# A change to a kernel

A Trainium2 kernel in Tile for eight cores. Each change is traced through the code before it is run; then its result is given, and at the end why.

## The inputs

From the reference program:

~~~python
D_MODEL = 1024
BATCH = 1
SEQ = 1024
DEPTH = 1
D_MIX = D_MODEL
A_HEADS = 8
A_HEAD_DIM = 64
D_A = A_HEADS * A_HEAD_DIM
B_GROUPS = 8
B_GROUP_DIM = 64
D_B = B_GROUPS * B_GROUP_DIM
D_IN = 2 * D_A + D_B
CHUNK = 128
N_EXPERTS = 64
TOP_K = 8
N_EXPERT_GROUPS = 8
TOPK_GROUPS = 4
D_EXPERT = 256
D_SHARED = 256
ROUTED_SCALE = 2.5
EXPERT_BLOCK = 128
EPS = 1e-6
kernel_name = "hybrid_sgu_fnet_moe_encoder"
_drawn_inputs = setup_float32
def setup_float32(seed: int = 0) -> dict:
    key = jax.random.key(0)
    ks = jax.random.split(key, 22)
    f32 = jnp.float32
    L = DEPTH
    def nrm(k, shape, scale):
        return jax.random.normal(k, shape, f32) * scale
    return {
        "x": jax.random.normal(ks[0], (BATCH, SEQ, D_MODEL), f32),
        "norm1_g": 1.0 + nrm(ks[1], (L, D_MODEL), 0.01),
        "w_in": nrm(ks[2], (L, D_MODEL, D_IN), D_MODEL ** -0.5),
        "sgu_ln_g": 1.0 + nrm(ks[3], (L, D_A), 0.01),
        "sgu_ln_b": nrm(ks[4], (L, D_A), 0.02),
        "w_spatial": nrm(ks[5], (L, A_HEADS, CHUNK, CHUNK), CHUNK ** -0.5),
        "b_spatial": 1.0 + nrm(ks[6], (L, A_HEADS, CHUNK), 0.01),
        "out_norm_a_g": 1.0 + nrm(ks[7], (L, D_A), 0.01),
        "out_norm_b_g": 1.0 + nrm(ks[8], (L, D_B), 0.01),
        "w_out": nrm(ks[9], (L, D_MIX, D_MODEL), D_MIX ** -0.5),
        "norm2_g": 1.0 + nrm(ks[10], (L, D_MODEL), 0.01),
        "w_router": nrm(ks[11], (L, D_MODEL, N_EXPERTS), D_MODEL ** -0.5),
        "router_bias": nrm(ks[12], (L, N_EXPERTS), 0.01),
        "w_gate": nrm(ks[13], (L, N_EXPERTS, D_MODEL, D_EXPERT), D_MODEL ** -0.5),
        "w_up": nrm(ks[14], (L, N_EXPERTS, D_MODEL, D_EXPERT), D_MODEL ** -0.5),
        "w_down": nrm(ks[15], (L, N_EXPERTS, D_EXPERT, D_MODEL), D_EXPERT ** -0.5),
        "ws_gate": nrm(ks[16], (L, D_MODEL, D_SHARED), D_MODEL ** -0.5),
        "ws_up": nrm(ks[17], (L, D_MODEL, D_SHARED), D_MODEL ** -0.5),
        "ws_down": nrm(ks[18], (L, D_SHARED, D_MODEL), D_SHARED ** -0.5),
        "final_norm_g": 1.0 + nrm(ks[19], (D_MODEL,), 0.01),
    }
def setup_float32(seed=0):
    import zlib
    import numpy as np
    out = dict(_drawn_inputs(seed))
    spreads = {}
    factors = {}
    for name, (base, spread) in spreads.items():
        noise = np.random.default_rng([zlib.crc32(name.encode()), seed]).standard_normal(out[name].shape)
        drawn = base * np.exp(spread * noise) if base else spread * noise
        out[name] = __import__('jax').numpy.asarray(drawn.astype(out[name].dtype))
    for name, factor in factors.items():
        out[name] = (out[name] * factor).astype(out[name].dtype)
    return out
def setup_inputs():
    return {k: jnp.asarray(v).astype(jnp.bfloat16) for k, v in setup_float32(0).items()}
~~~

## The kernel

This version passes the check below.

~~~python
import ml_dtypes
import numpy as np
from concourse import bass, mybir
from concourse.libnrt import PhysicalAddress, get_dma_mask_from_physical, logical_to_physical_core_id
BF = mybir.dt.bfloat16
F16 = mybir.dt.float16
F32 = mybir.dt.float32
I32 = mybir.dt.int32
U32 = mybir.dt.uint32
OP = mybir.AluOpType
AF = mybir.ActivationFunctionType
AX = mybir.AxisListType
ALL = ("core_a", "core_b", "hbm")
G8 = [list(range(8))]
EPS = 1e-6
RT1024 = 1024 ** -0.5
RT512 = 512 ** -0.5
NB = 2
HC = 128
CAP = NB * HC
CC = HC // 16
def input_shard_spec():
    return {
        "x": (None, ALL, None),
        "w_gate": (None, ALL, None, None),
        "w_up": (None, ALL, None, None),
        "w_down": (None, ALL, None, None),
    }
def _tables():
    bf = ml_dtypes.bfloat16
    k = np.arange(1024)
    ang = 2 * np.pi * ((k[:, None] * k[None, :]) % 1024) / 1024.0
    C, S = np.cos(ang) / 16.0, np.sin(ang) / 16.0
    dft = np.zeros((8, 128, 8, 256), np.float32)
    for c in range(8):
        for t in range(8):
            dft[c, :, t, 0:128] = C[t * 128:(t + 1) * 128, c * 128:(c + 1) * 128]
            dft[c, :, t, 128:256] = S[t * 128:(t + 1) * 128, c * 128:(c + 1) * 128]
    d = np.arange(64)
    a64 = 2 * np.pi * ((d[:, None] * d[None, :]) % 64) / 64.0
    cd = np.kron(np.eye(2), np.cos(a64)) / 16.0
    sd = -np.kron(np.eye(2), np.sin(a64)) / 16.0
    i = np.arange(128)
    ident = np.eye(128)
    ones = (i[:, None] // 64 == i[None, :] // 64).astype(np.float32)
    upper = (i[:, None] < i[None, :]) * ones
    rep = (i[:, None] % 16 == i[None, :] % 16).astype(np.float32)
    cst = np.concatenate([ident, cd, sd, upper, ones, rep], axis=1).astype(np.float16)
    sel = np.zeros((8, 512), np.float32)
    for h in range(8):
        sel[h, h * 64:(h + 1) * 64] = 1
    fc = np.zeros((128, 128), np.float32)
    fc[:, 0:16] = np.arange(16)[None, :]
    tri = (np.arange(8)[None, :] < np.arange(8)[:, None]).astype(np.float32)
    fc[:, 16:80] = tri.reshape(1, 64)
    fc[:, 80:88] = i[:, None] + 128 * np.arange(8)[None, :] + 1
    fc[:, 88:96] = (i[:, None] // 16 == np.arange(8)[None, :])
    fc[:, 96] = 1025 + i
    fc[:, 97] = 1153 + i
    fc[:, 98:114] = np.arange(16)[None, :] - 256
    return dft.astype(np.float16), cst, sel.astype(bf), fc
def kernel(tc, ins, outs):
    nc = tc.nc
    dft_np, cst_np, sel_np, fc_np = _tables()
    dft_d = nc.inline_tensor(dft_np, name="dft_tab")
    cst_d = nc.inline_tensor(cst_np, name="cst_tab")
    sel_d = nc.inline_tensor(sel_np, name="sel_tab")
    fc_d = nc.inline_tensor(fc_np, name="fc_tab")
    part = nc.dram_tensor("part", [1280, 1024], BF)
    dall = nc.dram_tensor("dall", [8, 128, 1024], BF)
    pid = nc.sync.partition_id()
    V, S, T, P, SY = nc.vector, nc.scalar, nc.tensor, nc.gpsimd, nc.sync
    with tc.sbuf_pool(name="sb", bufs=1) as sb, tc.sbuf_pool(name="rot", bufs=2) as rot, \
            tc.psum_pool(name="p1", bufs=4) as p1, tc.psum_pool(name="p2", bufs=2) as p2:
        def b1(shape, dtype=F32, name="b1"):
            return p1.tile(shape, dtype, tag="b1", name=name)
        def b2(shape, dtype=F32, name="b2"):
            return p2.tile(shape, dtype, tag="b2", name=name)
        def st(shape, dtype, name):
            return sb.tile(shape, dtype, name=name)
        ph1 = tc.sbuf_pool(name="ph1", bufs=1)
        ph1p = ph1.__enter__()
        def st1(shape, dtype, name):
            return ph1p.tile(shape, dtype, name=name)
        def expert_tiles(e, pool):
            res = []
            for lst, nm, src, shp in ((wg, "wg", "w_gate", [128, 8, 256]), (wu, "wu", "w_up", [128, 8, 256]),
                                      (wd, "wd", "w_down", [128, 2, 1024])):
                t = pool.tile(shp, BF, name="%s%d" % (nm, e))
                lst.append(t)
                res.append((t, src, e))
            return res
        def load_part(p, after=None):
            big(p[0][:], ins[p[1]][0, p[2]].rearrange("(k p) n -> p k n", p=128), after)
        def load_expert(e, pool, after=None):
            for p in expert_tiles(e, pool):
                load_part(p, after)
        e2w, scat, last_y = [], [], [None]
        paced, depth = [], [3]
        def big(out, in_, after=None):
            d = SY.dma_start(out=out, in_=in_)
            if after is not None:
                tc.add_manual_dep(d.ins, after.ins.name,
                                  mybir.DependencyInfo(mybir.DependencyClass.Sync, mybir.DependencyReason.DATA),
                                  reason="let the exchange go first")
            if len(paced) >= depth[0]:
                tc.add_manual_dep(d.ins, paced[-depth[0]].ins.name,
                                  mybir.DependencyInfo(mybir.DependencyClass.Sync, mybir.DependencyReason.DATA),
                                  reason="pace the loads")
            paced.append(d)
        x = st([128, 1024], BF, "x")
        SY.dma_start(out=x[:], in_=ins["x"][0])
        cst = st([128, 768], F16, "cst")
        S.dma_start(out=cst[:], in_=cst_d[:, :])
        vec = st1([24, 128], BF, "vec")
        S.dma_start(out=vec[0:8, :], in_=ins["norm1_g"][0].rearrange("(k p) -> k p", p=128))
        warm = st([128, 1], F32, "warm")
        V.memset(warm[:], 0.25)
        S.activation(warm[:], warm[:], AF.Gelu)
        zero = st([128, 1024], BF, "zero")
        V.memset(zero[:], 0.0)
        wtile = zero[:, 0:512]
        def warm_pe(n):
            pwm = b1([128, 512])
            for i in range(n):
                T.matmul(pwm[:], lhsT=wtile[:, 0:128], rhs=wtile, start=(i == 0), stop=(i == n - 1))
        warm_pe(11)
        win = st1([128, 8, 1536], BF, "win")
        win_v = ins["w_in"][0].rearrange("(k p) n -> p k n", p=128)
        def load_win(c0):
            for k0 in (0, 4):
                big(win[:, k0:k0 + 4, c0:c0 + 512], win_v[:, k0:k0 + 4, c0:c0 + 512])
        load_win(1024)
        SY.dma_start(out=vec[8:16, :], in_=ins["norm2_g"][0].rearrange("(k p) -> k p", p=128))
        SY.dma_start(out=vec[16:20, :], in_=ins["out_norm_a_g"][0].rearrange("(k p) -> k p", p=128))
        SY.dma_start(out=vec[20:24, :], in_=ins["out_norm_b_g"][0].rearrange("(k p) -> k p", p=128))
        load_win(512)
        g2t = st([128, 8], BF, "g2t")
        SY.dma_start(out=g2t[:], in_=ins["norm2_g"][0].rearrange("(p k) -> p k", k=8))
        rows = st1([1, 3072], BF, "rows")
        SY.dma_start(out=rows[:, 2048:2560], in_=ins["sgu_ln_g"][0:1, :])
        SY.dma_start(out=rows[:, 2560:3072], in_=ins["sgu_ln_b"][0:1, :])
        wsp = st1([128, 8, 128], BF, "wsp")
        SY.dma_start(out=wsp[:], in_=ins["w_spatial"][0].rearrange("h (a b) q -> (h a) b q", b=8))
        sel = st1([8, 512], BF, "sel")
        SY.dma_start(out=sel[:], in_=sel_d[:, :])
        bsp = st1([8, 128], BF, "bsp")
        SY.dma_start(out=bsp[:], in_=ins["b_spatial"][0])
        dft = st1([128, 8, 256], F16, "dft")
        big(dft[:], dft_d[bass.ds(pid, 1)].rearrange("o p t f -> (o p) t f"))
        wout = st1([128, 8, 1024], BF, "wout")
        wr = st([128, 8, 64], BF, "wr")
        rb = st([128, 64], BF, "rb")
        fc = st([128, 128], F32, "fc")
        wsgu = st([128, 8, 512], BF, "wsgu")
        wsd = st([128, 2, 1024], BF, "wsd")
        wg, wu, wd = [], [], []
        def load_shared(part_no, after):
            if part_no >= 2:
                f = part_no - 2
                big(wsd[:, f, :], ins["ws_down"][0, f * 128:(f + 1) * 128, :], after)
                return
            v = ins[("ws_gate", "ws_up")[part_no]][0].rearrange("(p k) n -> p k n", k=8)
            for k0 in (0, 4):
                big(wsgu[:, k0:k0 + 4, part_no * 256:part_no * 256 + 256], v[:, k0:k0 + 4, :], after)
        def load_rest(after):
            for k0 in (0, 4):
                big(win[:, k0:k0 + 4, 0:512], win_v[:, k0:k0 + 4, 0:512], after)
            SY.dma_start(out=rows[:, 0:1024], in_=ins["norm2_g"][0:1, :])
            SY.dma_start(out=rows[:, 1024:2048], in_=ins["final_norm_g"][:].unsqueeze(0))
            wout_v = ins["w_out"][0].rearrange("(k p) n -> p k n", p=128)
            for k0 in (0, 2, 4, 6):
                big(wout[:, k0:k0 + 2, :], wout_v[:, k0:k0 + 2, :])
            SY.dma_start(out=wr[:], in_=ins["w_router"][0].rearrange("(p k) n -> p k n", k=8))
            SY.dma_start(out=rb[:], in_=ins["router_bias"][0].partition_broadcast(128))
            SY.dma_start(out=fc[:], in_=fc_d[:, :])
            for e in range(2):
                load_expert(e, sb)
            e2w.extend(expert_tiles(2, sb))
            load_part(e2w[0])
        gub = [[st([128, CAP], F32, "gu%d%d" % (i, j)) for j in range(2)] for i in range(2)]
        for i in range(2):
            for j in range(2):
                P.memset(gub[i][j][:], 0.0)
        ident = cst[:, 0:128]
        cdm, sdm = cst[:, 128:256], cst[:, 256:384]
        upper, ones, repm = cst[:, 384:512], cst[:, 512:640], cst[:, 640:768]
        identf = st([128, 128], F32, "identf")
        P.tensor_copy(identf[:], ident)
        wrf = st([128, 8, 64], F32, "wrf")
        identb = st([128, 128], BF, "identb")
        V.tensor_copy(identb[:], ident)
        mhalf_t = st([128, 1], F32, "mhalf")
        P.memset(mhalf_t[:], -0.5)
        mhalf = mhalf_t[:]
        def rstd_of(mean_sq, name, other=EPS):
            r = st([128, 1], F32, name)
            V.tensor_scalar(r[:], mean_sq, other, None, OP.add)
            P.tensor_tensor(r[:], r[:], mhalf, OP.pow)
            return r
        junk = st([128, 1024], BF, "junk")
        ss1 = st([128, 1], F32, "ss1")
        S.activation(junk[:], x[:], AF.Square, scale=RT1024, accum_out=ss1[:])
        r1 = rstd_of(ss1[:], "r1")
        xs = st1([128, 1024], F16, "xs")
        S.activation(xs[:, 0:512], x[:, 0:512], AF.Copy, scale=r1[:])
        V.tensor_scalar(xs[:, 512:1024], x[:, 512:1024], r1[:], None, OP.mult)
        pv = b1([128, 8], BF)
        T.transpose(pv[:], vec[0:8, :], identb[0:8, 0:8])
        gcol = st([128, 24], F32, "gcol")
        g1t = st([128, 8], F32, "g1t")
        V.tensor_copy(g1t[:], pv[:])
        g1c, g2c, gac, gbc = g1t[:], g2t[:], gcol[:, 16:20], gcol[:, 20:24]
        px = b1([128, 8, 128], F16)
        for k in range(8):
            T.transpose(px[:, k, :], xs[:, k * 128:(k + 1) * 128], ident)
        xT = st1([128, 8, 128], F16, "xT")
        for k0 in (0, 4):
            V.tensor_tensor(xT[:, k0:k0 + 4, :], px[:, k0:k0 + 4, :],
                            g1c[:, k0:k0 + 4].unsqueeze(2).to_broadcast([128, 4, 128]), OP.mult)
        def proj(c0):
            ps = b1([128, 512])
            for k in range(8):
                T.matmul(ps[:], lhsT=xT[:, k, :], rhs=win[:, k, c0:c0 + 512], start=(k == 0), stop=(k == 7))
            return ps
        pz = proj(1024)
        zb = st1([128, 512], F16, "zb")
        S.copy(zb[:, 0:256], pz[:, 0:256])
        zcopy = V.tensor_copy(zb[:, 256:512], pz[:, 256:512])
        load_rest(zcopy)
        zall = st1([128, 8, 512], F16, "zall")
        with tc.collective(replica_groups=G8, shared_outs=[zall[:]], sems=1) as cc:
            (rs,) = cc.sems
            n = cc.remote_dma_broadcast_einops(zall[:], zb[:], remote_sem=rs, repeat="R p f -> S p R f")
            cc.wait_inc(rs, n, acquire=[zall[:]])
        g2r = st([128, 1024], BF, "g2r")
        fg = st([128, 512], BF, "fg")
        lng = st1([128, 512], BF, "lng")
        lnb = st1([128, 512], BF, "lnb")
        oner = st1([1, 128], BF, "oner")
        V.memset(oner[:], 1.0)
        def row_bcast(i):
            dst = (lng[:], lnb[:], g2r[:, 0:512], g2r[:, 512:1024], fg[0:64, :], fg[64:128, :])[i]
            c0 = (2048, 2560, 0, 512, 1024, 1536)[i]
            pr0 = b1([128, 512])
            T.matmul(pr0[:], lhsT=oner[:], rhs=rows[:, c0:c0 + 512], start=True, stop=True)
            S.copy(dst, pr0[:] if i < 4 else pr0[(i - 4) * 64:(i - 3) * 64, :])
        row_bcast(0)
        row_bcast(1)
        pvv = proj(512)
        v = st1([128, 512], F32, "v")
        S.activation(v[:], pvv[:], AF.Gelu)
        wst = st1([128, 8, 128], BF, "wst")
        pw = b1([128, 8, 128], BF)
        for h_ in range(8):
            T.transpose(pw[:, h_, :], wsp[:, h_, :], identb[:])
        V.tensor_copy(wst[:].rearrange("q h (a b) -> q b h a", b=8), pw[:].rearrange("q b (h a) -> q b h a", h=8))
        pv2 = b1([128, 24], BF)
        T.transpose(pv2[:], vec[:], identb[0:24, 0:24])
        V.tensor_copy(gcol[:], pv2[:])
        bst = st([128, 6], F32, "bst")
        V.bn_stats(bst[:], v[:])
        mv = st([128, 2], F32, "mv")
        V.bn_aggr(mv[:], bst[:])
        rv = st([128, 1], F32, "rv")
        V.tensor_scalar(rv[:], mv[:, 1:2], EPS, None, OP.add)
        P.tensor_tensor(rv[:], rv[:], mhalf, OP.pow)
        vn = st1([128, 512], F32, "vn")
        V.scalar_tensor_tensor(vn[:], v[:], mv[:, 0:1], lng[:], OP.subtract, OP.mult)
        vl = st1([128, 512], F16, "vl")
        V.scalar_tensor_tensor(vl[:], vn[:], rv[:], lnb[:], OP.mult, OP.add)
        warm_pe(8)
        ab = st1([128, 4, 256], F16, "ab")
        for j2 in range(2):
            pab = b1([128, 2, 256])
            for jj in range(2):
                j = j2 * 2 + jj
                for t in range(8):
                    T.matmul(pab[:, jj, :], lhsT=zall[:, t, j * 128:(j + 1) * 128], rhs=dft[:, t, :],
                             start=(t == 0), stop=(t == 7))
            if j2 == 0:
                V.tensor_copy(ab[:, 0:2, :], pab[:])
            else:
                S.copy(ab[:, 2:4, :], pab[:])
        pu = proj(0)
        u = st1([128, 512], F16, "u")
        S.activation(u[:], pu[:], AF.Gelu)
        pm = b1([128, 512])
        T.matmul(pm[:], lhsT=bsp[:], rhs=sel[:], start=True, stop=False)
        for h_ in range(8):
            T.matmul(pm[:, h_ * 64:(h_ + 1) * 64], lhsT=wst[:, h_, :], rhs=vl[:, h_ * 64:(h_ + 1) * 64],
                     start=False, stop=(h_ == 7))
        ya = st1([128, 512], F16, "ya")
        V.tensor_tensor(ya[:], pm[:], u[:], OP.mult)
        pya = b1([128, 4, 128], F16)
        for j in range(4):
            T.transpose(pya[:, j, :], ya[:, j * 128:(j + 1) * 128], ident)
        yaT = st1([128, 4, 128], F16, "yaT")
        V.tensor_tensor(yaT[:], pya[:], gac.unsqueeze(2).to_broadcast([128, 4, 128]), OP.mult)
        pyb = b1([128, 4, 128])
        T.matmul(pyb[:], lhsT=cdm, rhs=ab[:, :, 0:128], start=True, stop=False)
        T.matmul(pyb[:], lhsT=sdm, rhs=ab[:, :, 128:256], start=False, stop=True)
        ybT = st1([128, 4, 128], F16, "ybT")
        V.tensor_tensor(ybT[:], pyb[:], gbc.unsqueeze(2).to_broadcast([128, 4, 128]), OP.mult)
        sqb = st1([128, 4, 128], BF, "sqb")
        S.activation(sqb[:], pyb[:], AF.Square, scale=RT512)
        ssa = st([128, 1], F32, "ssa")
        S.activation(junk[:, 0:512], ya[:], AF.Square, scale=RT512, accum_out=ssa[:])
        ra = rstd_of(ssa[:], "ra")
        h = st([128, 1024], F32, "h")
        po = b2([128, 1024])
        for hf in range(2):
            for j in range(4):
                T.matmul(po[:, hf * 512:(hf + 1) * 512], lhsT=yaT[:, j, :],
                         rhs=wout[:, j, hf * 512:(hf + 1) * 512], start=(j == 0), stop=(j == 3))
            sl = slice(hf * 512, (hf + 1) * 512)
            V.scalar_tensor_tensor(h[:, sl], po[:, sl], ra[:], x[:, sl], OP.mult, OP.add)
        one16 = st([128, 1], F16, "one16")
        V.memset(one16[:], 1.0)
        pss = b1([128, 1])
        for j in range(4):
            T.matmul(pss[:], lhsT=sqb[:, j, :], rhs=one16[:], start=(j == 0), stop=(j == 3))
        rbn = rstd_of(pss[:], "rbn")
        po2 = b2([128, 1024])
        for hf in range(2):
            for j in range(4):
                T.matmul(po2[:, hf * 512:(hf + 1) * 512], lhsT=ybT[:, j, :],
                         rhs=wout[:, 4 + j, hf * 512:(hf + 1) * 512], start=(j == 0), stop=(j == 3))
        ss2 = st([128, 2], F32, "ss2")
        for hf in range(2):
            sl = slice(hf * 512, (hf + 1) * 512)
            V.scalar_tensor_tensor(h[:, sl], po2[:, sl], rbn[:], h[:, sl], OP.mult, OP.add)
            S.activation(junk[:, sl], h[:, sl], AF.Square, scale=RT1024, accum_out=ss2[:, hf:hf + 1])
        S.activation(warm[:], ss2[:, 1:2], AF.Sigmoid)
        for i in range(2, 6):
            row_bcast(i)
        P.tensor_copy(wrf[:], wr[:])
        ss2t = st([128, 1], F32, "ss2t")
        V.tensor_scalar(ss2t[:], ss2[:, 0:1], EPS, None, OP.add)
        r2 = rstd_of(ss2[:, 1:2], "r2", ss2t[:])
        ph1.__exit__(None, None, None)
        ph3 = tc.sbuf_pool(name="ph3", bufs=1)
        ph3p = ph3.__enter__()
        rcva = ph3p.tile([128, 8192], BF, name="rcv")
        rcv = [rcva[:, i * 4096:(i + 1) * 4096].rearrange("p (r f) -> p r f", r=8) for i in range(2)]
        xrp_cm = tc.sbuf_pool(name="xrp", bufs=8)
        xrp = xrp_cm.__enter__()
        ph2 = tc.sbuf_pool(name="ph2", bufs=1)
        ph2p = ph2.__enter__()
        hn16 = st([128, 1024], BF, "hn16")
        for hf in range(2):
            sl = slice(hf * 512, (hf + 1) * 512)
            V.scalar_tensor_tensor(hn16[:, sl], h[:, sl], r2[:], g2r[:, sl], OP.mult, OP.mult)
        gall = st([128, 8, 8], F32, "gall")
        cc_cm = tc.collective(replica_groups=G8, shared_outs=[dall[:], gall[:]], sems=2)
        cc = cc_cm.__enter__()
        s0, s1 = cc.sems
        n0 = cc.remote_dma_broadcast_einops(dall[:].rearrange("r p f -> p r f"), hn16[:],
                                            remote_sem=s0, repeat="R p f -> S p R f")
        hnf = st([128, 8, 128], F32, "hnf")
        hnT = st([128, 8, 128], BF, "hnT")
        for hf in range(2):
            ph = b1([128, 4, 128])
            for j in range(4):
                k = hf * 4 + j
                T.transpose(ph[:, j, :], h[:, k:1024:8], identf[:])
            V.tensor_tensor(hnf[:, hf * 4:hf * 4 + 4, :], ph[:],
                            g2c[:, hf * 4:hf * 4 + 4].unsqueeze(2).to_broadcast([128, 4, 128]), OP.mult)
        plg = b1([128, 64])
        for k in range(8):
            T.matmul(plg[:], lhsT=hnf[:, k, :], rhs=wrf[:, k, :], start=(k == 0), stop=(k == 7))
        sc = st([128, 8, 8], F32, "sc")
        S.activation(sc[:].rearrange("p g e -> p (g e)"), plg[:], AF.Sigmoid, scale=r2[:])
        S.activation(warm[:], sc[:, 0, 0:1], AF.Silu)
        bi = st([128, 8, 8], F32, "bi")
        V.tensor_tensor(bi[:].rearrange("p g e -> p (g e)"), sc[:].rearrange("p g e -> p (g e)"), rb[:], OP.add)
        m8 = st([128, 8, 8], F32, "m8")
        for g in range(8):
            V.max(m8[:, g, :], bi[:, g, :])
        gs = st([128, 8], F32, "gs")
        V.tensor_tensor(gs[:], m8[:, :, 0], m8[:, :, 1], OP.add)
        t4 = st([128, 8], F32, "t4")
        V.max(t4[:], gs[:])
        V.memset(t4[:, 4:8], 3e38)
        rg = st([128, 8], F32, "rg")
        V.match_replace(rg[:], t4[:], gs[:], -3e38)
        V.tensor_scalar(rg[:], rg[:], -2e38, -1e30, OP.is_ge, OP.mult)
        mk = st([128, 8, 8], F32, "mk")
        V.tensor_tensor(mk[:], bi[:], rg[:].unsqueeze(2).to_broadcast([128, 8, 8]), OP.add)
        t8 = st([128, 8], F32, "t8")
        V.max(t8[:], mk[:])
        rep = st([128, 8, 8], F32, "rep")
        V.match_replace(rep[:], t8[:], mk[:], -3e38)
        wt = st([128, 64], F32, "wt")
        wsum = st([128, 1], F32, "wsum")
        V.scalar_tensor_tensor(wt[:], rep[:].rearrange("p g e -> p (g e)"), -2e38,
                               sc[:].rearrange("p g e -> p (g e)"), OP.is_lt, OP.mult, accum_out=wsum[:])
        V.reciprocal(wsum[:], wsum[:])
        gates = st([128, 64], F32, "gates")
        gates_i = V.tensor_scalar(gates[:], wt[:], wsum[:], 2.5, OP.mult, OP.mult)
        n1 = cc.remote_dma_broadcast_einops(gall[:], gates[:], remote_sem=s1,
                                            rearrange="R p (S e) -> S p R e")
        cc.wait_inc(s0, n0, acquire=[dall[:]])
        cc.wait_inc(s1, n1, acquire=[gall[:]])
        cc_cm.__exit__(None, None, None)
        part_v = part[:, :].rearrange("(t p) f -> p t f", p=128)
        depth[0] = 2
        load_part(e2w[1], gates_i)
        load_part(e2w[2], gates_i)
        for t0 in (0, 2, 4):
            big(part_v[:, t0:t0 + 2, :], zero[:].unsqueeze(1).to_broadcast([128, 2, 1024]), gates_i)
        msk = st([128, 8, 8], BF, "msk")
        V.tensor_scalar(msk[:], gall[:], 0.0, None, OP.is_gt)
        ppos = b1([128, 8, 8])
        T.matmul(ppos[:], lhsT=upper, rhs=msk[:], start=True, stop=False)
        for t in range(7):
            T.matmul(ppos[:, t + 1:8, :], lhsT=ones,
                     rhs=msk[:, t, :].unsqueeze(1).to_broadcast([128, 7 - t, 8]),
                     start=False, stop=(t == 6))
        pcnt8 = b1([1, NB, 8, 8])
        for b in range(NB):
            T.matmul(pcnt8[:, b], lhsT=ones[:, b * 64:b * 64 + 1], rhs=msk[:], start=True, stop=True)
        pcnt = st([1, NB, 8], F32, "pcnt")
        V.tensor_reduce(pcnt[:], pcnt8[:].rearrange("p b t e -> p b e t"), AX.X, OP.add)
        cnt = st([1, 8], I32, "cnt")
        cntf = st([1, 8], I32, "cntf")
        V.tensor_reduce(cntf[:], pcnt[:].rearrange("p b e -> p e b"), AX.X, OP.max)
        most = st([1, 1], I32, "most")
        V.tensor_reduce(most[:], pcnt[:].rearrange("p b e -> p (b e)"), AX.X, OP.max)
        V.tensor_scalar(cnt[:], cntf[:], 1, HC, OP.max, OP.min)
        posi = st([128, 8, 8], I32, "posi")
        V.scalar_tensor_tensor(posi[:], msk[:], -4096.0, ppos[:], OP.mult, OP.add)
        pr = st([128, 8, 8], I32, "pr")
        pq = st([128, 8, 8], I32, "pq")
        V.tensor_scalar(pq[:], posi[:], 4, None, OP.arith_shift_right)
        V.tensor_scalar(pr[:], posi[:], 15, None, OP.bitwise_and)
        oa = st([128, 8, 8, 16], F16, "oa")
        oq = st([128, 8, 8, CC], F16, "oq")
        ob = st([128, 8, 8, 2, CC], F16, "ob")
        io = fc[:, 0:16]
        io2 = fc[:, 98:98 + CC]
        dm = fc[:, 88:96]
        xm = st([128, NB, 8, 2 * CC], F16, "xm")
        gsl = st([128, NB, 8], F32, "gsl")
        vsl = st([128, NB, 8], F32, "vsl")
        sidx = st([128, NB, 8], U32, "sidx")
        tmp = st([128, 2, NB * 8, CC], F32, "tmp")
        gidx = st([128, NB, 8], U32, "gidx")
        emp = st([128, NB, 8], F32, "emp")
        def behind(d, first):
            tc.add_manual_dep(d.ins, first.ins.name,
                              mybir.DependencyInfo(mybir.DependencyClass.NoSync, mybir.DependencyReason.DATA),
                              reason="the token lists first")
        def dispatch(rnd):
            pqr = pq
            if rnd:
                V.tensor_scalar(pqx[:], pq[:], CC * rnd, None, OP.subtract)
                pqr = pqx
            for t0 in (0, 4):
                ts = slice(t0, t0 + 4)
                bc = [128, 4, 8, 16]
                bq = [128, 4, 8, CC]
                V.tensor_tensor(oq[:, ts, :, :], pqr[:, ts, :].unsqueeze(3).to_broadcast(bq),
                                io2.unsqueeze(1).unsqueeze(1).to_broadcast(bq), OP.is_equal)
                P.tensor_tensor(ob[:, ts, :, 1, :], oq[:, ts, :, :],
                                gall[:, ts, :].unsqueeze(3).to_broadcast(bq), OP.mult)
                o_i = V.tensor_tensor(oa[:, ts, :, :], pr[:, ts, :].unsqueeze(3).to_broadcast(bc),
                                io.unsqueeze(1).unsqueeze(1).to_broadcast(bc), OP.is_equal)
                for t in range(t0, t0 + 4):
                    a_i = S.activation(ob[:, t, :, 0, :], oq[:, t, :, :], AF.Copy, scale=fc[:, 80 + t:81 + t])
            px0 = [b1([128, 8, 2 * CC]) for _ in range(NB)]
            for t in range(8):
                for b in range(NB):
                    half = slice(b * 64, (b + 1) * 64)
                    T.matmul(px0[b][:], lhsT=oa[half, t, :, :].rearrange("p e r -> p (e r)"),
                             rhs=ob[half, t, :, :, :].rearrange("p e a c -> p (e a c)"), start=(t == 0), stop=(t == 7))
            for b in range(NB):
                V.tensor_tensor(xm[:, b], px0[b][:], dm.unsqueeze(2).to_broadcast([128, 8, 2 * CC]), OP.mult)
            pidx = b1([128, NB * 8, 2, CC])
            t_i = T.matmul(pidx[:], lhsT=repm, rhs=xm[:], start=True, stop=True)
            dmb = dm.unsqueeze(1).to_broadcast([128, NB * 8, CC])
            V.tensor_tensor(tmp[:, 0], pidx[:, :, 0, :], dmb, OP.mult)
            V.tensor_reduce(vsl[:].rearrange("p b e -> p (b e)"), tmp[:, 0], AX.X, OP.add)
            g_i = V.tensor_scalar(gidx[:], vsl[:], -1.0, 0.0, OP.add, OP.max)
            behind(V.tensor_tensor(tmp[:, 1], pidx[:, :, 1, :], dmb, OP.mult), g_i)
            V.tensor_reduce(gsl[:].rearrange("p b e -> p (b e)"), tmp[:, 1], AX.X, OP.add)
            for b in range(NB):
                V.tensor_scalar(emp[:, b, :], vsl[:, b, :], 0.0, fc[:, 96 + b:97 + b], OP.is_equal, OP.mult)
            v_i = V.scalar_tensor_tensor(sidx[:], vsl[:], -1.0, emp[:], OP.add, OP.add)
            return t_i, a_i, v_i, o_i
        pqx = st([128, 8, 8], I32, "pqx")
        E = mybir.EngineType
        def load_counts(engines):
            return nc.values_load_multi_w_load_instructions(
                cnt[0:1, :], engines=engines, min_val=1, max_val=HC,
                skip_runtime_bounds_check_because="clamped to 1..HC when written")
        def shapes(eng, e0, base, dim, vals):
            return eng.move_shape([eng.shape_register(base + e0 + i) for i in range(4)],
                                  [((1, vals[e0 + i]), dim) for i in range(4)])
        _, counts_t = load_counts([E.PE])
        shapes(T, 0, 8, (128, 1), counts_t)
        shapes(T, 0, 0, (HC, NB), counts_t)
        t_i, a_i, v_i, o_i = dispatch(0)
        for t0 in (6, 7):
            big(part_v[:, t0, :], zero[:], v_i)
        load_expert(3, ph2p)
        drows = dall[:].rearrange("r p f -> (r p) f")
        xrs, xgs, hTs, halves, last_g = {}, {}, {}, ([], []), []
        def gather(e, behind=None, spare=False):
            for b in range(NB):
                xr = rcva[:, b * 1024:(b + 1) * 1024] if spare else xrp.tile([128, 1024], BF, name="xr")[:]
                g_i = P.indirect_dma_start(
                    out=xr, out_offset=None, in_=drows,
                    in_offset=bass.IndirectOffsetOnAxis(ap=gidx[:, b, e:e + 1], axis=0))
                if behind is not None:
                    tc.add_manual_dep(g_i.ins, behind.ins.name,
                                      mybir.DependencyInfo(mybir.DependencyClass.NoSync, mybir.DependencyReason.DATA),
                                      reason="the scatter goes first")
                last_g.append(g_i)
                xrs[e, b, spare] = xr
        def turn(e, dyn=True):
            xg = rot.tile([128, 8, CAP], BF, name="xg")
            def ts_(ap):
                return ap.shape_from_register(T.shape_register(8 + e)) if dyn else ap
            for b in range(NB):
                xr = xrs.pop((e, b, not dyn))
                pt = b1([128, 8, 128], BF)
                for k in range(8):
                    T.matmul(ts_(pt[:, k, :]), lhsT=xr[:, k * 128:(k + 1) * 128], rhs=ts_(identb[:]),
                             start=True, stop=True, is_transpose=True)
                for eng, copy, k0 in ((V, V.tensor_copy, 0), (S, lambda o, i: S.activation(o, i, AF.Copy), 4)):
                    dst, src = xg[:, k0:k0 + 4, b * 128:(b + 1) * 128], pt[:, k0:k0 + 4, :]
                    if dyn:
                        dst = dst.shape_from_register(eng.shape_register(8 + e))
                        src = src.shape_from_register(eng.shape_register(16 + e))
                    copy(dst, src)
            xgs[e] = xg
        def gate_up(e, dyn=True):
            xg = xgs.pop(e)
            hT = rot.tile([128, 2, CAP], BF, name="hT")
            def ts_(ap):
                return ap.shape_from_register(T.shape_register(e)) if dyn else ap
            def ss_(ap):
                return ap.shape_from_register(S.shape_register(e)) if dyn else ap
            pgu = [b1([128, 2, CAP]) for _ in range(2)]
            for i, (w, fn) in enumerate(((wg, AF.Silu), (wu, AF.Copy))):
                for f in range(2):
                    for k in range(8):
                        T.matmul(ts_(pgu[f][:, i, :]),
                                 lhsT=w[e][:, k, f * 128:(f + 1) * 128],
                                 rhs=ts_(xg[:, k, :]),
                                 start=(k == 0), stop=(k == 7))
                    S.activation(ss_(gub[f][i][:]), ss_(pgu[f][:, i, :]), fn)
                    if i:
                        V.tensor_tensor(hT[:, f, :], gub[f][0][:], gub[f][1][:], OP.mult)
            hTs[e] = hT
        def down(e):
            hT = hTs.pop(e)
            for b in range(NB):
                pd = b2([128, 1024])
                for hf in range(2):
                    for f in range(2):
                        T.matmul(pd[:, hf * 512:(hf + 1) * 512], lhsT=hT[:, f, b * 128:(b + 1) * 128],
                                 rhs=wd[e][:, f, hf * 512:(hf + 1) * 512], start=(f == 0), stop=(f == 1))
                y = rot.tile([128, 1024], BF, name="y", bufs=4)
                S.activation(y[:, 0:512], pd[:, 0:512], AF.Copy, scale=gsl[:, b, e:e + 1])
                V.tensor_scalar(y[:, 512:1024], pd[:, 512:1024], gsl[:, b, e:e + 1], None, OP.mult)
                sca = P.indirect_dma_start(out=part[:, :],
                                           out_offset=bass.IndirectOffsetOnAxis(ap=sidx[:, b, e:e + 1], axis=0),
                                           in_=y[:], in_offset=None, compute_op=OP.add)
                scat.append(sca)
                for other in halves[1 - b]:
                    tc.declare_no_dep(sca.ins, other, reason="the halves hold distinct tokens")
                halves[b].append(sca.ins)
        lds, (most_v,) = nc.values_load_multi_w_load_instructions(
            most[0:1, 0:1], engines=[E.PE, E.Activation, E.DVE, E.Pool], min_val=0, max_val=512)
        lds2, counts = load_counts([E.Activation, E.DVE])
        for ds, order in ((lds, {E.PE: t_i, E.Activation: a_i, E.DVE: v_i}), (lds2, {E.Activation: a_i, E.DVE: o_i})):
            for d in ds:
                if d.ins.engine in order:
                    behind(d, order[d.ins.engine])
        for e0 in (0, 4):
            for eng in (V, S):
                ms = (shapes(eng, e0, 8, (CAP, 4), counts), shapes(eng, e0, 16, (128, 4), counts))
                if e0 and eng is V:
                    for m in ms:
                        behind(m, v_i)
            shapes(S, e0, 0, (HC, NB), counts)
        for m in (shapes(T, 4, 8, (128, 1), counts_t), shapes(T, 4, 0, (HC, NB), counts_t)):
            behind(m, t_i)
        for e in range(4):
            gather(e)
        for e in range(4, 8):
            load_expert(e, ph2p, after=last_g[1])
        with tc.If(most_v > HC):
            _, full = nc.values_load_multi_w_load_instructions(
                cntf[0:1, :], engines=[E.PE, E.Activation, E.DVE, E.Pool], min_val=0, max_val=512)
            for rnd in range(1, 512 // HC):
                with tc.If(most_v > HC * rnd):
                    dispatch(rnd)
                    for e in range(8):
                        with tc.If(full[e] > HC * rnd):
                            gather(e, spare=True)
                            turn(e, dyn=False)
                            gate_up(e, dyn=False)
                            down(e)
            dispatch(0)
        warm_pe(7)
        turn(0)
        gather(4)
        for e in range(8):
            gate_up(e)
            if e + 1 < 8:
                turn(e + 1)
            if e + 5 < 8:
                gather(e + 5)
            down(e)
            if e == 4:
                S.copy(hnT[:], hnf[:])
            if e in (5, 6):
                tick = st([128, 1], F32, f"tick{e}")
                tick_i = P.memset(tick[:], 0.0)
                behind(tick_i, scat[-1])
                if e == 6:
                    depth[0] = 4
                for part_no in ((0,), (1, 2, 3))[e - 5]:
                    load_shared(part_no, tick_i)
        ph2.__exit__(None, None, None)
        tail = tc.sbuf_pool(name="tail", bufs=1)
        tailp = tail.__enter__()
        fall = tailp.tile([128, 2, 8, 512], BF, name="fall")
        cc_cm = tc.collective(replica_groups=G8, shared_outs=rcv + [fall[:]], sems=8)
        cc = cc_cm.__enter__()
        warm_pe(2)
        part_s = part[0:1024, :].rearrange("(s i p) (c f) -> i c p s f", i=2, p=64, c=2)
        quarters = [(i, slice(j * 256, (j + 1) * 256)) for i in range(2) for j in range(2)]
        ns = []
        for q, (i, js) in enumerate(quarters):
            ns.append(cc.remote_dma_broadcast_einops(rcv[i][:, :, js], part_s[i][:, :, :, js], remote_sem=cc.sems[q],
                                                     rearrange="R c p S f -> S (c p) R f"))
            for sca in halves[1 - i]:
                tc.declare_no_dep(cc.last_trigger.ins, sca, reason="the halves hold distinct tokens")
        for q, (i, js) in enumerate(quarters):
            cc.wait_inc(cc.sems[q], ns[q], acquire=[rcv[i][:, :, js]])
        pcs = [[b1([128, 256]) for _ in range(2)] for _ in range(2)]
        def cols(c, j):
            return slice(c * 512 + j * 256, c * 512 + j * 256 + 256)
        def resid(i):
            for j in range(2):
                for c in range(2):
                    T.matmul(pcs[i][j][c * 64:(c + 1) * 64, :], lhsT=identf[:, i * 64:(i + 1) * 64],
                             rhs=h[:, cols(c, j)], start=True, stop=False)
        def warm_b2(n, first=None):
            pwm = b2([128, 512])
            for i in range(n):
                m = T.matmul(pwm[:], lhsT=wtile[:, 0:128], rhs=wtile, start=(i == 0), stop=(i == n - 1))
                if first is not None:
                    behind(m, first)
        pg = b2([128, 2, 256])
        for g in range(2):
            for k in range(8):
                m_i = T.matmul(pg[:, g, :], lhsT=hnT[:, k, :], rhs=wsgu[:, k, g * 256:(g + 1) * 256],
                               start=(k == 0), stop=(k == 7))
            resid(g)
        sg = st([128, 256], F32, "sg")
        S.activation(sg[:], pg[:, 0, :], AF.Silu, scale=r2[:])
        sh = st([128, 256], BF, "sh")
        V.scalar_tensor_tensor(sh[:], pg[:, 1, :], r2[:], sg[:], OP.mult, OP.mult)
        psh = b2([128, 2, 128], BF)
        for f in range(2):
            T.transpose(psh[:, f, :], sh[:, f * 128:(f + 1) * 128], identb[:])
        shT = st([128, 2, 128], BF, "shT")
        V.tensor_copy(shT[:], psh[:])
        warm_b2(1)
        rep64 = st([128, 128], F32, "rep64")
        for c in range(2):
            V.tensor_tensor(rep64[:, c * 64:(c + 1) * 64], identf[:, 0:64], identf[:, 64:128], OP.add)
        def shared_down(i, first=None):
            for f in range(2):
                for j in range(2):
                    for c in range(2):
                        m = T.matmul(pcs[i][j][c * 64:(c + 1) * 64, :], lhsT=shT[:, f, i * 64:(i + 1) * 64],
                                     rhs=wsd[:, f, cols(c, j)], start=False, stop=False)
                        if first is not None:
                            behind(m, first)
            return m
        d_i = shared_down(0)
        ssf = st([128, 2, 2], F32, "ssf")
        rf = st([128, 2], F32, "rf")
        fin = st([128, 2, 512], BF, "fin")
        eps_t = st([128, 1], F32, "eps")
        V.memset(eps_t[:], EPS)
        S.activation(warm[:], shT[:, 0, 0:1], AF.Sqrt, scale=0.0)
        tmp = st([128, 2, 512], F32, "tmp")
        def stat(i):
            pst = b2([128, 1])
            for j in range(2):
                t = T.matmul(pst[:], lhsT=rep64[:], rhs=ssf[:, i, j:j + 1], start=(j == 0), stop=(j == 1))
            S.activation(rf[:, i:i + 1], pst[:], AF.Sqrt, bias=eps_t[:])
            V.reciprocal(rf[:, i:i + 1], rf[:, i:i + 1])
            V.tensor_scalar(fin[:, i, 0:256], tmp[:, i, 0:256], rf[:, i:i + 1], None, OP.mult)
            S.activation(fin[:, i, 256:512], tmp[:, i, 256:512], AF.Copy, scale=rf[:, i:i + 1])
            return t
        warm_b2(2, d_i)
        for i in range(2):
            for j in range(2):
                js = slice(j * 256, (j + 1) * 256)
                if not i and j:
                    warm_b2(1, m_i)
                if i and not j:
                    shared_down(1, m_i)
                for r in range(8):
                    m_i = T.matmul(pcs[i][j][:], lhsT=ident, rhs=rcv[i][:, r, js], start=False, stop=(r == 7))
                    if i and not j and r == 0:
                        t_s = stat(0)
                    if i:
                        behind(m_i, t_s)
                S.activation(junk[:, js], pcs[i][j][:], AF.Square, scale=RT1024, accum_out=ssf[:, i, j:j + 1])
                V.tensor_tensor(tmp[:, i, js], pcs[i][j][:], fg[:, js], OP.mult)
        stat(1)
        pieces = [(i, slice(j * 256, (j + 1) * 256)) for i in range(2) for j in range(2)]
        out_v = outs[0][0].rearrange("(r i p) (c f) -> i c p r f", i=2, p=64, c=2)
        for arm in tc.SwitchCoreId([mybir.EngineType.Pool], n=128):
            r = arm.logical % 8
            base = arm.logical - r
            phys = [logical_to_physical_core_id(base + q, arm.node_id_4) for q in range(8)]
            mask = [get_dma_mask_from_physical(p_, phys[0]) for p_ in phys]
            dst = PhysicalAddress.from_phys(phys[0], node_id=arm.node_id_4)
            for q, (i, js) in enumerate(pieces):
                cc.remote_dma(fall[:, i, r, js], fin[:, i, js], remote_sem=cc.sems[4 + q], pid=dst.pnc,
                              routing_id=dst.rid, dma_engine_mask=mask[r])
            if r == 0:
                for q, (i, js) in enumerate(pieces):
                    cc.wait_inc(cc.sems[4 + q], sum(bin(m).count("1") for m in mask), acquire=[fall[:, i, :, js]])
        cc_cm.__exit__(None, None, None)
        with tc.If(SY.partition_id() == 0):
            for i, js in pieces:
                for c in range(2):
                    SY.dma_start(out=out_v[i, c][:, :, js], in_=fall[c * 64:(c + 1) * 64, i, :, js])
        tail.__exit__(None, None, None)
        xrp_cm.__exit__(None, None, None)
        ph3.__exit__(None, None, None)
~~~

## The check

Each version is built for the chip and then run in the instruction-level simulator with its race detector on. The run must end, and the outputs must be finite and agree with the reference within bounds. A version can fail by a data race, a semaphore race, a deadlock, NaN or inf, wrong values, a read of memory that it has not written, or a refusal by the build. The simulator fills memory that was never written with NaN and refuses most reads of bytes that still belong to an earlier tile. Tile gives a tile its slot at its first write; tiles of one tag take their slots in the order in which the code first writes them, while other ready work may be reordered; a deadlock over slots is found when the kernel is built. The race detector takes semaphore waits and drains, with what follows from them, as order. Queue order serves between TensorE's matmuls and transposes, except in the row-tile case below; on another engine it does not order a compute instruction's write after an earlier compute instruction's read, whatever the distance. It also counts as data races, when nothing orders them, two engines on one PSUM bank and 32-partition quadrant, reads included; two matmuls from different row tiles of one tiling mode into one bank and quadrant; and two Pool instructions in which different Q7 cores both read or both write the same 16 partitions, the cores being counted from each operand's start partition. A wait on an engine's compute instruction covers its earlier compute instructions. Most reads of SBUF or PSUM bytes last written under another tensor's name are refused, padding included.

## Change 1, to the kernel above

~~~diff
--- before.py
+++ after.py
@@ -692,10 +692,15 @@
         V.memset(eps_t[:], EPS)
         S.activation(warm[:], shT[:, 0, 0:1], AF.Sqrt, scale=0.0)
         tmp = st([128, 2, 512], F32, "tmp")
-        def stat(i):
+        def stat(i, after=None):
             pst = b2([128, 1])
             for j in range(2):
                 t = T.matmul(pst[:], lhsT=rep64[:], rhs=ssf[:, i, j:j + 1], start=(j == 0), stop=(j == 1))
+                if not i and not j:
+                    behind(t, after)
+                    d_last = shared_down(1, t)
+                elif not i:
+                    behind(t, d_last)
             S.activation(rf[:, i:i + 1], pst[:], AF.Sqrt, bias=eps_t[:])
             V.reciprocal(rf[:, i:i + 1], rf[:, i:i + 1])
             V.tensor_scalar(fin[:, i, 0:256], tmp[:, i, 0:256], rf[:, i:i + 1], None, OP.mult)
@@ -705,14 +710,14 @@
         for i in range(2):
             for j in range(2):
                 js = slice(j * 256, (j + 1) * 256)
+                if i and not j:
+                    a_last = m_i
                 if not i and j:
                     warm_b2(1, m_i)
-                if i and not j:
-                    shared_down(1, m_i)
                 for r in range(8):
                     m_i = T.matmul(pcs[i][j][:], lhsT=ident, rhs=rcv[i][:, r, js], start=False, stop=(r == 7))
                     if i and not j and r == 0:
-                        t_s = stat(0)
+                        t_s = stat(0, a_last)
                     if i:
                         behind(m_i, t_s)
                 S.activation(junk[:, js], pcs[i][j][:], AF.Square, scale=RT1024, accum_out=ssf[:, i, j:j + 1])
~~~

### Trace

1. The hunks in order.
 - Hunk 1: `stat` gains `after`. For i=0 the first `pst` matmul is put behind `after`; then `shared_down(1, t)` is issued between the two `pst` matmuls; the second is put behind `d_last`. Touches `pst` (tag b2), `pcs[1][*]`, `shT`, `wsd`.
 - Hunk 2: `a_last = m_i` is taken at i=1, j=0; the old `shared_down(1, m_i)` is removed; `stat(0, a_last)` is called.

2. Names. `behind(d, first)` uses `d.ins` and `first.ins.name`; it adds a NoSync edge. For `stat(1)`, `after=None`: with i=1, `not i and not j` is False and `elif not i` is False, so `behind` never sees None. For i=0, j=0 binds `d_last`, and j=1 uses it. `shared_down` returns `m`, its last matmul. `t` after the loop is the second `pst` matmul. `a_last` is bound on trip i=1, j=0, before the r loop, and equals the last matmul of i=0, j=1.

3. Program order at i=1, j=0. r=0: `m_i = T.matmul(pcs[1][0], ident, rcv[1][:,0,0:256], start=False, stop=False)` is traced first. Then `stat(0, a_last)` traces pst j=0, eight `shared_down(1)` matmuls, pst j=1, then ACT and DVE work. Then `behind(m_i, t_s)` places the r=0 matmul behind pst j=1.

4. Is there a cycle? In traced order the r=0 matmul writes `pcs[1][0]`, and the shared_down matmuls write `pcs[1][0]` afterwards. Tile tracks write-after-write on the same tile: stage 0 records "RAW/WAR/WAW deps via tile access history". That would make shared_down(1, j=0) depend on the r=0 matmul. The manual edges that bear on it: r=0 matmul after t_s (pst j=1), which stands in the passing code too; and, new, pst j=1 after `d_last`; `d_last` is the shared_down matmul with f=1, j=1, c=1, on `pcs[1][1]`.

5. Follow the edges. shared_down order for i=1: f=0: j0c0, j0c1, j1c0, j1c1; f=1: j0c0, j0c1, j1c0, j1c1. `d_last` writes `pcs[1][1][64:128]`. Its recorded accesses on that tile are resid(1) and f=0 j1c1, plus j1c0 if tracking goes by bank. None of these is the r=0 matmul on `pcs[1][0]`. So `d_last` does not directly depend on r=0. pst j=1 shares a bank with pst j=0 only. Hence the direct cycle r=0 → t_s → d_last → r=0 is absent unless a chain leads through the j=0 shared matmuls; `d_last` has only `behind(m, t)` with t = pst j=0.

6. So is the resulting order r0 → (shared j=0)? Edges: shared j0 after r0 (WAW), r0 after pst j=1, pst j=1 after d_last. The shared j=0 matmuls then run after r=0, which is acyclic. Later r=1..7 on `pcs[1][0]` follow shared j=0 by WAW and end with stop=True. All are accumulations (start=False) following the resid start=True, so the sum is order-independent up to fp32 rounding.

7. Could the j=0 group be closed early? r=7 is traced after stat, so it follows the shared j=0 writes. The Square read of `pcs[1][0]` is traced after r=7 and sees everything.

8. Does the scheduler accept edges pointing against trace order? In the passing code `behind(m_i, t_s)` for r=0 is already such an edge: m_i is traced before stat(0)'s matmuls. There t_s depends on `ssf`, not on r=0. So the backward edge form is established, and the added edges (`t` behind `a_last`, the shared matmuls behind `t`, `d_last` before pst j=1) all point forward in trace order.

9. Do the two `pst` matmuls interleaved with others corrupt accumulation? pst has start at j=0 in its own b2 slot (two banks per slot by the [128,1024] size); the shared matmuls have start=False and write `pcs` banks. As the Trainium skill's PSUM page states, first_mm clears only its own bank and quadrants; nothing else there starts between. Row tiles: K is 128 for shT and rep64, so all are full-height; output columns 0:64 and 64:128 are column tiles.

10. Slots of b2 (bufs=2): pg, psh, warm_b2(1), warm_b2(2), warm_b2(1), pst0, pst1. First writes keep code order. Before, shared_down(1) used no b2 tile, and it still uses none. pst0 takes the older slot, whose warm matmuls are already done.

11. Waits: pst j=0 needs `ssf[:,0,0:1]` from ACT, pst j=1 `ssf[:,0,1:2]`. That Square reads `pcs[0][1]`, finished by a_last. The shared matmuls need `shT` and `wsd`, already read by shared_down(0). Nothing there waits on rcv[1] beyond r=0, whose arrival leads to no return edge.

12. Removed call: shared_down(1) still happens exactly once (stat(0) only). Old order put it before r=0; now it is split around r=0. Riskiest access: the shared writes to `pcs[1][0]` traced after r=0; TensorE queue order and WAW tracking close it. Residual risk is a hidden same-engine dependency making the backward edge cyclic. The forecast is a pass.

Verdict before the run: it passes the check (chance of passing: 66 in 100).

### Result

The version passed the check.

## Why change 1 passed

A near version deadlocked:

~~~text
concourse.bass_interp.DeadlockException: Deadlock detected!
Core 0, ins I-4141, InstMatmult from kernel.py::713 deadlocked waiting for instruction I-4144, InstMatmult from kernel.py::698 to start in instruction I-4141
Core 0, ins I-4143, InstMatmult from kernel.py::698 deadlocked waiting for instruction I-4141, InstMatmult from kernel.py::713 to start in instruction I-4143
Core 0, ins I-4144, InstMatmult from kernel.py::698 deadlocked waiting for instruction I-4152, InstMatmult from kernel.py::682 to start in instruction I-4144
Core 0, ins I-4144, InstMatmult from kernel.py::698 deadlocked waiting for instruction I-4143, InstMatmult from kernel.py::698 to start in instruction I-4144
[cut]
~~~

From that version to this one:

~~~diff
--- before.py
+++ after.py
@@ -693,10 +693,13 @@
         S.activation(warm[:], shT[:, 0, 0:1], AF.Sqrt, scale=0.0)
         tmp = st([128, 2, 512], F32, "tmp")
-        def stat(i):
+        def stat(i, after=None):
             pst = b2([128, 1])
             for j in range(2):
                 t = T.matmul(pst[:], lhsT=rep64[:], rhs=ssf[:, i, j:j + 1], start=(j == 0), stop=(j == 1))
-                if not i:
-                    behind(t, m_i if not j else shared_down(1, t))
+                if not i and not j:
+                    behind(t, after)
+                    d_last = shared_down(1, t)
+                elif not i:
+                    behind(t, d_last)
             S.activation(rf[:, i:i + 1], pst[:], AF.Sqrt, bias=eps_t[:])
             V.reciprocal(rf[:, i:i + 1], rf[:, i:i + 1])
@@ -708,4 +711,6 @@
             for j in range(2):
                 js = slice(j * 256, (j + 1) * 256)
+                if i and not j:
+                    a_last = m_i
                 if not i and j:
                     warm_b2(1, m_i)
@@ -713,5 +718,5 @@
                     m_i = T.matmul(pcs[i][j][:], lhsT=ident, rhs=rcv[i][:, r, js], start=False, stop=(r == 7))
                     if i and not j and r == 0:
-                        t_s = stat(0)
+                        t_s = stat(0, a_last)
                     if i:
                         behind(m_i, t_s)
~~~

The weak place is the backward edge `behind(m_i, t_s)`: the r = 0 matmul into `pcs[1][0]` is traced before the `pst` matmuls, yet must follow the second of them. The added edges must therefore not lead back to it. `a_last = m_i` is taken before the r loop, so `behind(t, after)` names the last matmul of `pcs[0][1]`. In `stat(0)` the shared matmuls follow the first `pst` matmul, and `behind(t, d_last)` puts the second after the last of them. `d_last` writes `pcs[1][1]`, not the r = 0 target, so no chain returns.

The near version broke both. `behind(t, m_i ...)` read `m_i` after the r = 0 matmul had been assigned: I-4143 waits for I-4141, I-4141 for I-4144, and I-4144 for I-4143. At j = 1, `shared_down(1, t)` put its matmuls behind `t` while `t` was put behind their last: I-4144 waits for I-4152. The reverse wait is in the code; the message is cut before any line for it.

The deciding rule, that an instruction cannot start when its edges form a cycle, comes from the message; the manual edges come from the code, and the wait of I-4144 for I-4143, two writes of one `pst` tile, is shown by the message.

On a chip. No chip run of this version is shown, and a pass in the simulator leaves that open.

The trace in hindsight. Steps 4 and 5 decided it: they followed r = 0 to the second `pst` matmul, on to `d_last`, and found that `d_last` writes `pcs[1][1]`. Step 8 rightly noted that the backward edge already stood in the passing code; there `stat(0)` depended on nothing that followed r = 0. The slot order in step 10 recounts correctly, seven tiles ending in the two `pst`. The pass settles the doubt left in step 12 about a hidden same-engine dependency closing the cycle in the simulator. No step rested on left-out lines.

To carry over. When ordering edges are added around an instruction that already has an edge to a later-traced one, check which object each Python variable names when the edge is made, and follow the edges for a return path, including a helper's result used as predecessor of the instruction passed to it.
